# Splitting the first two MLP weight units ahead of the norm, with the chunk loops on ScalarE and GpSimd rotated and their last trip peeled

A Trainium2 kernel in raw Bass, reviewed for correctness before it was run.

## The reference

~~~python
import math
import jax, jax.numpy as jnp
from jax import lax
import numpy as np
D_MODEL = 1024
BATCH = 1
SEQ = 512
DEPTH = 2
CTX_LEN = 256
GRID_W = 64
N_EVEN = (DEPTH + 1) // 2
N_ODD = DEPTH // 2
EPS = 1e-6
N_MOD = 6
D_FF = 4 * D_MODEL
C_HYENA = D_MODEL // 2
HYENA_ORDER = 2
HYENA_SHORT_W = 3
N_BANDS = 16
FILTER_EMB = 1 + 2 * N_BANDS
FILTER_HIDDEN = 64
DECAY_MIN = math.log(100.0) / 1.5
DECAY_MAX = math.log(100.0) / 0.3
DIFF_HEAD_DIM = 64
DIFF_V_DIM = 2 * DIFF_HEAD_DIM
DIFF_HEADS = (D_MODEL // 2) // DIFF_V_DIM
C_DIFF = DIFF_HEADS * DIFF_V_DIM
QK_WIDTH = DIFF_HEADS * 2 * DIFF_HEAD_DIM
HY_WIDTH = 3 * C_HYENA
D_EVEN_IN = HY_WIDTH + 2 * QK_WIDTH + C_DIFF
EVEN_SPLITS = (HY_WIDTH, HY_WIDTH + QK_WIDTH, HY_WIDTH + 2 * QK_WIDTH)
KV_START = HY_WIDTH + QK_WIDTH
ROPE_AXIS = DIFF_HEAD_DIM // 2
ROPE_BASE = 10000.0
Q_BLOCK = 128
D_RNN = 1280
RG_BLOCKS = 16
RG_BS = D_RNN // RG_BLOCKS
RG_CONV_W = 4
RG_CONV_LEFT = 2
RG_C = 8.0
kernel_name = 'hybrid_hyena_diffattn_rglru_dit'
def rms_norm(x, g):
    xf = x.astype(jnp.float32)
    y = xf * lax.rsqrt(jnp.mean(xf * xf, axis=-1, keepdims=True) + EPS)
    return (y * g.astype(jnp.float32)).astype(x.dtype)
def modulate(x, g, shift, scale):
    return rms_norm(x, g) * (1.0 + scale) + shift
def ada_mod(cond, w, b, n):
    m = jax.nn.silu(cond) @ w[:, :n * D_MODEL] + b[:n * D_MODEL]
    return jnp.split(m, n, axis=-1)
def dw_conv(x, w, b, left):
    width, L = w.shape[0], x.shape[1]
    xp = jnp.pad(x, ((0, 0), (left, width - 1 - left), (0, 0)))
    return sum(w[j] * xp[:, j:j + L] for j in range(width)) + b
def sq_relu_mlp(x, w1, w2):
    return jnp.square(jax.nn.relu(x @ w1)) @ w2
def hyena_filters(L, w1, b1, w2, b2, w3, b3, freq, decay):
    t = jnp.arange(L, dtype=jnp.float32) / L
    bands = jnp.arange(1, N_BANDS + 1, dtype=jnp.float32)
    ang = 2.0 * math.pi * t[:, None] * bands
    feats = jnp.concatenate([t[:, None], jnp.cos(ang), jnp.sin(ang)], axis=-1)
    h = jnp.sin(freq * (feats @ w1 + b1))
    h = jnp.sin(freq * (h @ w2 + b2))
    h = (h @ w3 + b3).reshape(L, HYENA_ORDER, 2, C_HYENA)
    h = h * jnp.exp(-t[:, None, None, None] * jnp.abs(decay))
    hf, hb = h[:, :, 0], h[:, :, 1]
    return jnp.concatenate([hf, jnp.zeros_like(hf[:1]), hb[:0:-1]], axis=0)
def fft_long_conv(u, k_hat, bias):
    L = u.shape[1]
    U = jnp.fft.rfft(u.astype(jnp.float32), n=2 * L, axis=1)
    y = jnp.fft.irfft(U * k_hat, n=2 * L, axis=1)[:, :L]
    return (y + u * bias).astype(u.dtype)
def hyena_mix(u3, short_w, short_b, hy_bias, fparams):
    L = u3.shape[1]
    u3 = dw_conv(u3, short_w, short_b, 1)
    v, x1, x2 = jnp.split(u3, 3, axis=-1)
    k_hat = jnp.fft.rfft(hyena_filters(L, *fparams), axis=0)
    z = x1 * fft_long_conv(v, k_hat[:, 0], hy_bias[0])
    z = x2 * fft_long_conv(z, k_hat[:, 1], hy_bias[1])
    return z
def axial_rope(x, rows, cols):
    freqs = ROPE_BASE ** (-jnp.arange(0, ROPE_AXIS, 2, dtype=jnp.float32) / ROPE_AXIS)
    def rot(xa, pos):
        ang = pos[:, None] * freqs
        cos = jnp.cos(ang)[:, None, None, :]
        sin = jnp.sin(ang)[:, None, None, :]
        a1, a2 = jnp.split(xa, 2, axis=-1)
        return jnp.concatenate([a1 * cos - a2 * sin, a2 * cos + a1 * sin], axis=-1)
    out = jnp.concatenate([rot(x[..., :ROPE_AXIS], rows), rot(x[..., ROPE_AXIS:], cols)], axis=-1)
    return out.astype(x.dtype)
def diff_attend(q, k, v, lam):
    s = jnp.einsum('bqhjd,bkhjd->bhjqk', q, k).astype(jnp.float32) * (DIFF_HEAD_DIM ** -0.5)
    p = jax.nn.softmax(s, axis=-1)
    a = p[:, :, 0] - lam * p[:, :, 1]
    return jnp.einsum('bhqk,bkhe->bqhe', a.astype(v.dtype), v)
def diff_heads_out(o, subln_g, lam_init):
    B, L = o.shape[:2]
    return (rms_norm(o, subln_g) * (1.0 - lam_init)).reshape(B, L, C_DIFF)
def even_mixer(h_ctx, h_lat, rows, cols, w_in, w_out, short_w, short_b,
               f_w1, f_b1, f_w2, f_b2, f_w3, f_b3, f_freq, f_decay, hy_bias,
               lq1, lk1, lq2, lk2, subln_g, lam_init, ctx_out):
    B, L, _ = h_lat.shape
    Lc = h_ctx.shape[1]
    fparams = (f_w1, f_b1, f_w2, f_b2, f_w3, f_b3, f_freq, f_decay)
    lam = jnp.exp(jnp.sum(lq1 * lk1)) - jnp.exp(jnp.sum(lq2 * lk2)) + lam_init
    qk_shape = (DIFF_HEADS, 2, DIFF_HEAD_DIM)
    u_lat, q_lat, k_lat, v_lat = jnp.split(h_lat @ w_in, EVEN_SPLITS, axis=-1)
    q_lat = axial_rope(q_lat.reshape(B, L, *qk_shape), rows, cols)
    k_lat = axial_rope(k_lat.reshape(B, L, *qk_shape), rows, cols)
    v_lat = v_lat.reshape(B, L, DIFF_HEADS, DIFF_V_DIM)
    if ctx_out:
        u_ctx, q_ctx, k_ctx, v_ctx = jnp.split(h_ctx @ w_in, EVEN_SPLITS, axis=-1)
        q_ctx = q_ctx.reshape(B, Lc, *qk_shape)
    else:
        k_ctx, v_ctx = jnp.split(h_ctx @ w_in[:, KV_START:], 2, axis=-1)
    k_ctx = k_ctx.reshape(B, Lc, *qk_shape)
    v_ctx = v_ctx.reshape(B, Lc, DIFF_HEADS, DIFF_V_DIM)
    k_all = jnp.concatenate([k_lat, k_ctx], axis=1)
    v_all = jnp.concatenate([v_lat, v_ctx], axis=1)
    n_blk = L // Q_BLOCK
    q_blocks = jnp.moveaxis(q_lat.reshape(B, n_blk, Q_BLOCK, *qk_shape), 1, 0)
    o_lat = lax.map(lambda qb: diff_attend(qb, k_all, v_all, lam), q_blocks)
    o_lat = jnp.moveaxis(o_lat, 0, 1).reshape(B, L, DIFF_HEADS, DIFF_V_DIM)
    y_lat = jnp.concatenate([hyena_mix(u_lat, short_w, short_b, hy_bias, fparams),
                             diff_heads_out(o_lat, subln_g, lam_init)], axis=-1) @ w_out
    if not ctx_out:
        return None, y_lat
    o_ctx = diff_attend(q_ctx, k_ctx, v_ctx, lam)
    y_ctx = jnp.concatenate([hyena_mix(u_ctx, short_w, short_b, hy_bias, fparams),
                             diff_heads_out(o_ctx, subln_g, lam_init)], axis=-1) @ w_out
    return y_ctx, y_lat
def rglru_gates(xc, wa, ba, wx, bx, lam):
    B, L, _ = xc.shape
    xb = xc.reshape(B, L, RG_BLOCKS, RG_BS)
    r = jax.nn.sigmoid(jnp.einsum('blnc,ncd->blnd', xb, wa).reshape(B, L, D_RNN) + ba)
    i = jax.nn.sigmoid(jnp.einsum('blnc,ncd->blnd', xb, wx).reshape(B, L, D_RNN) + bx)
    log_a = -RG_C * r.astype(jnp.float32) * jax.nn.softplus(-lam.astype(jnp.float32))
    a = jnp.exp(log_a)
    b = jnp.sqrt(-jnp.expm1(2.0 * log_a)) * (i * xc).astype(jnp.float32)
    return a, b
def _combine(left, right):
    return (left[0] * right[0], right[0] * left[1] + right[1])
def linear_scan(a, b, h0):
    A, Bc = lax.associative_scan(_combine, (a, b), axis=1)
    return Bc if h0 is None else Bc + A * h0[:, None, :]
def odd_mixer(h_ctx, h_lat, w_in, w_out, conv_w, conv_b, wa, ba, wx, bx, lam, ctx_out):
    g_lat, x_lat = jnp.split(h_lat @ w_in, 2, axis=-1)
    if ctx_out:
        g_ctx, x_ctx = jnp.split(h_ctx @ w_in, 2, axis=-1)
    else:
        x_ctx = h_ctx @ w_in[:, D_RNN:]
    x_ctx = dw_conv(x_ctx, conv_w, conv_b, RG_CONV_LEFT)
    x_lat = dw_conv(x_lat, conv_w, conv_b, RG_CONV_LEFT)
    h_lat_dirs, h_ctx_dirs = [], []
    for d in range(2):
        flip = (lambda t: jnp.flip(t, axis=1)) if d == 1 else (lambda t: t)
        a_c, b_c = rglru_gates(flip(x_ctx), wa[d], ba[d], wx[d], bx[d], lam[d])
        h_c = linear_scan(a_c, b_c, None)
        a_l, b_l = rglru_gates(flip(x_lat), wa[d], ba[d], wx[d], bx[d], lam[d])
        h_lat_dirs.append(flip(linear_scan(a_l, b_l, h_c[:, -1])))
        if ctx_out:
            h_ctx_dirs.append(flip(h_c))
    y_lat = ((h_lat_dirs[0] + h_lat_dirs[1]).astype(g_lat.dtype) * jax.nn.gelu(g_lat)) @ w_out
    if not ctx_out:
        return None, y_lat
    y_ctx = ((h_ctx_dirs[0] + h_ctx_dirs[1]).astype(g_ctx.dtype) * jax.nn.gelu(g_ctx)) @ w_out
    return y_ctx, y_lat
def setup_inputs(seed: int = 0) -> dict:
    key = jax.random.key(seed)
    ks = iter(jax.random.split(key, 48))
    def nrm(shape, scale):
        return scale * jax.random.normal(next(ks), shape, jnp.float32)
    D = D_MODEL
    decay0 = jnp.linspace(DECAY_MIN, DECAY_MAX, C_HYENA, dtype=jnp.float32)
    a0 = jax.random.uniform(next(ks), (N_ODD, 2, D_RNN), jnp.float32, 0.9, 0.999)
    s0 = a0 ** (1.0 / RG_C)
    rg_lam = jnp.log(s0) - jnp.log1p(-s0)
    return {
        'x': nrm((BATCH, SEQ, D), 1.0),
        'c': nrm((BATCH, D), 1.0),
        'ctx': nrm((BATCH, CTX_LEN, D), 1.0),
        'c_ctx': nrm((D,), 1.0),
        'ada_w': nrm((DEPTH, D, N_MOD * D), 0.5 * D ** -0.5),
        'ada_b': nrm((DEPTH, N_MOD * D), 0.02),
        'norm1_g': 1.0 + nrm((DEPTH, D), 0.02),
        'norm2_g': 1.0 + nrm((DEPTH, D), 0.02),
        'mlp_w1': nrm((DEPTH, D, D_FF), D ** -0.5),
        'mlp_w2': nrm((DEPTH, D_FF, D), D_FF ** -0.5),
        'final_g': 1.0 + nrm((D,), 0.02),
        'ev_w_in': nrm((N_EVEN, D, D_EVEN_IN), D ** -0.5),
        'ev_w_out': nrm((N_EVEN, C_HYENA + C_DIFF, D), (C_HYENA + C_DIFF) ** -0.5),
        'hy_short_w': nrm((N_EVEN, HYENA_SHORT_W, HY_WIDTH), HYENA_SHORT_W ** -0.5),
        'hy_short_b': nrm((N_EVEN, HY_WIDTH), 0.02),
        'hy_f_w1': nrm((N_EVEN, FILTER_EMB, FILTER_HIDDEN), FILTER_EMB ** -0.5),
        'hy_f_b1': nrm((N_EVEN, FILTER_HIDDEN), 0.02),
        'hy_f_w2': nrm((N_EVEN, FILTER_HIDDEN, FILTER_HIDDEN), FILTER_HIDDEN ** -0.5),
        'hy_f_b2': nrm((N_EVEN, FILTER_HIDDEN), 0.02),
        'hy_f_w3': nrm((N_EVEN, FILTER_HIDDEN, HYENA_ORDER * 2 * C_HYENA), 0.05 * FILTER_HIDDEN ** -0.5),
        'hy_f_b3': nrm((N_EVEN, HYENA_ORDER * 2 * C_HYENA), 0.005),
        'hy_f_freq': 1.0 + nrm((N_EVEN, FILTER_HIDDEN), 0.1),
        'hy_f_decay': decay0 + nrm((N_EVEN, HYENA_ORDER, 2, C_HYENA), 0.1),
        'hy_bias': nrm((N_EVEN, HYENA_ORDER, C_HYENA), 1.0),
        'df_lq1': nrm((N_EVEN, DIFF_HEAD_DIM), 0.1),
        'df_lk1': nrm((N_EVEN, DIFF_HEAD_DIM), 0.1),
        'df_lq2': nrm((N_EVEN, DIFF_HEAD_DIM), 0.1),
        'df_lk2': nrm((N_EVEN, DIFF_HEAD_DIM), 0.1),
        'df_subln_g': 1.0 + nrm((N_EVEN, DIFF_V_DIM), 0.02),
        'od_w_in': nrm((N_ODD, D, 2 * D_RNN), D ** -0.5),
        'od_w_out': nrm((N_ODD, D_RNN, D), D_RNN ** -0.5),
        'rg_conv_w': nrm((N_ODD, RG_CONV_W, D_RNN), RG_CONV_W ** -0.5),
        'rg_conv_b': nrm((N_ODD, D_RNN), 0.02),
        'rg_wa': nrm((N_ODD, 2, RG_BLOCKS, RG_BS, RG_BS), RG_BS ** -0.5),
        'rg_ba': nrm((N_ODD, 2, D_RNN), 0.02),
        'rg_wx': nrm((N_ODD, 2, RG_BLOCKS, RG_BS, RG_BS), RG_BS ** -0.5),
        'rg_bx': nrm((N_ODD, 2, D_RNN), 0.02),
        'rg_lam': rg_lam,
    }
def reference(x, c, ctx, c_ctx, ada_w, ada_b, norm1_g, norm2_g, mlp_w1, mlp_w2, final_g,
              ev_w_in, ev_w_out, hy_short_w, hy_short_b, hy_f_w1, hy_f_b1, hy_f_w2, hy_f_b2,
              hy_f_w3, hy_f_b3, hy_f_freq, hy_f_decay, hy_bias, df_lq1, df_lk1, df_lq2, df_lk2,
              df_subln_g, od_w_in, od_w_out, rg_conv_w, rg_conv_b, rg_wa, rg_ba, rg_wx, rg_bx, rg_lam):
    B, L, _ = x.shape
    ROWS = L // GRID_W
    rows = jnp.repeat(jnp.arange(ROWS, dtype=jnp.float32), GRID_W)
    cols = jnp.tile(jnp.arange(GRID_W, dtype=jnp.float32), ROWS)
    c_lat = c[:, None, :]
    h_lat, h_ctx = x, ctx
    for i in range(DEPTH):
        last = i == DEPTH - 1
        j = i // 2
        sh1, sc1, g1, sh2, sc2, g2 = ada_mod(c_lat, ada_w[i], ada_b[i], N_MOD)
        if last:
            csh1, csc1 = ada_mod(c_ctx, ada_w[i], ada_b[i], 2)
        else:
            csh1, csc1, cg1, csh2, csc2, cg2 = ada_mod(c_ctx, ada_w[i], ada_b[i], N_MOD)
        n_lat = modulate(h_lat, norm1_g[i], sh1, sc1)
        n_ctx = modulate(h_ctx, norm1_g[i], csh1, csc1)
        if i % 2 == 0:
            y_ctx, y_lat = even_mixer(
                n_ctx, n_lat, rows, cols, ev_w_in[j], ev_w_out[j], hy_short_w[j], hy_short_b[j],
                hy_f_w1[j], hy_f_b1[j], hy_f_w2[j], hy_f_b2[j], hy_f_w3[j], hy_f_b3[j], hy_f_freq[j],
                hy_f_decay[j], hy_bias[j], df_lq1[j], df_lk1[j], df_lq2[j], df_lk2[j], df_subln_g[j],
                0.8 - 0.6 * math.exp(-0.3 * i), not last)
        else:
            y_ctx, y_lat = odd_mixer(
                n_ctx, n_lat, od_w_in[j], od_w_out[j], rg_conv_w[j], rg_conv_b[j],
                rg_wa[j], rg_ba[j], rg_wx[j], rg_bx[j], rg_lam[j], not last)
        h_lat = h_lat + g1 * y_lat
        h_lat = h_lat + g2 * sq_relu_mlp(modulate(h_lat, norm2_g[i], sh2, sc2), mlp_w1[i], mlp_w2[i])
        if not last:
            h_ctx = h_ctx + cg1 * y_ctx
            h_ctx = h_ctx + cg2 * sq_relu_mlp(modulate(h_ctx, norm2_g[i], csh2, csc2), mlp_w1[i], mlp_w2[i])
    return rms_norm(h_lat, final_g)
_drawn_inputs = setup_inputs
def setup_inputs(seed=0):
    import zlib
    import numpy as np
    out = dict(_drawn_inputs(seed))
    spreads = {}
    factors = {'norm1_g': 3.099,
     'norm2_g': 5.031,
     'final_g': 8.03,
     'hy_short_b': 5.288,
     'hy_f_b1': 8.0,
     'hy_f_b2': 8.0,
     'hy_f_freq': 7.057,
     'df_lq1': 58.464,
     'df_lk1': 64.0,
     'df_lq2': 3.787,
     'df_lk2': 4.992,
     'df_subln_g': 64.0,
     'rg_ba': 64.0,
     'rg_bx': 40.965,
     'rg_conv_b': 6.07}
    for name, (base, spread) in spreads.items():
        noise = np.random.default_rng([zlib.crc32(name.encode()), seed]).standard_normal(out[name].shape)
        drawn = base * np.exp(spread * noise) if base else spread * noise
        out[name] = __import__('jax').numpy.asarray(drawn.astype(out[name].dtype))
    for name, factor in factors.items():
        out[name] = (out[name] * factor).astype(out[name].dtype)
    return out
~~~

## The kernel before

This version passed the check below.

Parts that the change does not touch are left out, as marked.

~~~python
import math
from contextlib import ExitStack
import numpy as np
import concourse.bass as bass
from concourse import mybir
F32 = mybir.dt.float32
F32R = mybir.dt.float32r
ALU = mybir.AluOpType
ACT = mybir.ActivationFunctionType
AX = mybir.AxisListType
P = 128
D = 1024
KT = D // P
LAT, CTX = 512, 256
TOK = LAT + CTX
TT = TOK // P
LT, CT = LAT // P, CTX // P
EPS = 1e-6
CH = 512
CHT = CH // P
HEADS = 4
HD = 64
DFF = 4096
DR = 1280
RT = DR // P
RB = 80
NCHUNK = 4
WCOLS = 256
RING = 4
LAM_INIT = 0.8 - 0.6 * math.exp(-0.3 * 0)
ADA_BLOCKS = 6 * D // WCOLS
EVIN_COLS = (0, 1, 10, 11, 2, 3, 4, 5, 6, 7, 8, 9)
B_ADA0 = 0
B_EVIN = B_ADA0 + ADA_BLOCKS
B_EVOUT = B_EVIN + 12
B_MLP0 = B_EVOUT + 4
B_ODIN = B_MLP0 + 32
B_ODOUT = B_ODIN + 10
B_MLP1 = B_ODOUT + 8
BLOCKS = B_MLP1 + 32
U_EVIN = 0
U_EVOUT = U_EVIN + 24
U_MLP0 = U_EVOUT + 8
U_ODIN = U_MLP0 + 64
U_ODOUT = U_ODIN + 20
U_MLP1 = U_ODOUT + 8
ADA_PER_CHUNK = ADA_BLOCKS // NCHUNK
ADA_LOAD = (1, 4, 6, 8, 12, 14)
ADA_AFTER = (1, 3, 5, 9, 11, 13)
TILES = {}
_order = []
for _name, _n, _by in (("xt", KT, "a"), ("khat", 24, "a"), ("hyv", 4, "d"), ("v", 4, "a"), ("hyx", 8, "d"), ("qk", 8, "a"),
                       ("inv0", 4, "d"), ("inv1", 4, "d"), ("wout", KT, "d"),
                       ("mlp0", 0, "")):
    TILES[_name] = len(_order)
    _order += [_by] * _n
_order += (["a"] * 8 + ["d"] * 8) * NCHUNK
for _name, _n, _by in (("g", RT, "a"), ("x", RT, "d"), ("gates", 40, "a"), ("odout", KT, "d"), ("mlp1", 0, "")):
    TILES[_name] = len(_order)
    _order += [_by] * _n
_order += (["a"] * 8 + ["d"] * 8) * NCHUNK
TILES["out"] = len(_order)
_order += ["a"] * LT
UNIT_TILE = ([TILES["hyv"] + _j for _j in range(24)] + [TILES["wout"] + _j for _j in range(8)]
             + [TILES["mlp0"] + _j for _j in range(64)] + [TILES["g"] + _j for _j in range(20)]
             + [TILES["odout"] + _j for _j in range(8)] + [TILES["mlp1"] + _j for _j in range(64)])
LAST_UNIT = {}
for _b, _u, _n, _per in ((B_EVIN, U_EVIN, 12, 2), (B_EVOUT, U_EVOUT, 4, 2), (B_MLP0, U_MLP0, 32, 2),
                         (B_ODIN, U_ODIN, 10, 2), (B_ODOUT, U_ODOUT, 8, 1), (B_MLP1, U_MLP1, 32, 2)):
    for _j in range(_n):
        LAST_UNIT[_b + _j] = _u + _per * (_j + 1) - 1
FREED = []
_count = {"a": 0, "d": 0}
for _by in _order:
    _count[_by] += 1
    FREED.append((_by, _count[_by]))
ROWS = [
    [("ada_b0", 48), ("ada_b1", 48), ("c", 8), ("c_ctx", 8)],
    [("norm1_0", 8), ("norm1_1", 8), ("norm2_0", 8), ("norm2_1", 8), ("final", 8), ("short_w", 36), ("short_b", 12),
     ("subln", 1)],
    [("conv_w", 40), ("conv_b", 10), ("ba", 20), ("bx", 20), ("lam", 20)],
]
COL = {}
for _i, _rows in enumerate(ROWS):
    _at = 0
    for _name, _n in _rows:
        COL[_name] = (_i, _at, _n)
        _at += _n
CHUNK_T = 5
RECTS = []
PAIRS = []
for _b in range(8):
    _cuts = sorted({RB * _b, RB * (_b + 1)} | {128 * k for k in range(6) if RB * _b < 128 * k < RB * (_b + 1)})
    _parts = list(zip(_cuts[:-1], _cuts[1:]))
    for _r in _parts:
        for _c in _parts:
            RECTS.append((_b, _r[0], _r[1], _c[0], _c[1]))
            _pair = (_c[0] // 128, _r[0] // 128)
            if _pair not in PAIRS:
                PAIRS.append(_pair)
PAIRS.sort()
NP_ = len(PAIRS)
GATE_TILES = [(ch, d, m) for ch in range(2) for d in range(2) for m in range(CHUNK_T)]
GROUPS = [GATE_TILES[a:a + n] for q in range(4) for a, n in ((5 * q, 3), (5 * q + 3, 2))]
def constants():
    out = {}
    feats = []
    for n in (LAT, CTX):
        t = np.arange(n, dtype=np.float64) / n
        ang = 2.0 * np.pi * t[:, None] * np.arange(1, 17)
        feats.append(np.concatenate([t[:, None], np.cos(ang), np.sin(ang)], -1))
    out["k_feats"] = np.concatenate(feats, 0).T
    for n, s in ((LAT, "lat"), (CTX, "ctx")):
        t = np.arange(n)[:, None].astype(np.float64)
        k = np.arange(n)[None, :].astype(np.float64)
        whole = np.pi * t * (2 * k + 1) / (2 * n)
        half = np.pi * (2 * t + 1) * (2 * k + 1) / (4 * n)
        out["k_fil_" + s] = np.stack([np.cos(whole), np.sin(whole)]).reshape(2, n // P, P, n)
        out["k_con_" + s] = np.stack([np.cos(half), np.sin(half)]).reshape(2, n // P, P, n)
    out["k_negt"] = -np.concatenate([np.arange(LAT) / LAT, np.arange(CTX) / CTX]).reshape(TT, P).T
    freqs = 10000.0 ** (-np.arange(0, 32, 2) / 32.0)
    tok = np.arange(LAT)
    pos = {0: tok // 64, 1: tok % 64}
    cos, sin, swap = np.zeros((P, LAT)), np.zeros((P, LAT)), np.zeros((P, P))
    for r in range(P):
        d = r % 64
        ang = pos[d // 32] * freqs[d % 16]
        first = d % 32 < 16
        cos[r] = np.cos(ang)
        sin[r] = -np.sin(ang) if first else np.sin(ang)
        swap[r + 16 if first else r - 16, r] = 1.0
    out["k_cos"], out["k_sin"], out["k_swap"], out["k_ident"] = cos, sin, swap, np.eye(P)
    return {n: np.ascontiguousarray(a.astype(np.float32)) for n, a in out.items()}
def backbone(nc, A, out):
    C = {n: A[n] for n in A if n.startswith("k_")}
    with ExitStack() as ctx:
        def sb(name, shape, at=ctx, dt=F32):
            return at.enter_context(nc.sbuf_tensor(name, shape, dt))
        def sem(name):
            return ctx.enter_context(nc.semaphore(name))
        XT = sb("XT", [P, KT, TOK])
# ... lines 142 to 154 left out
        acc = ctx.enter_context(nc.psum_tensor("acc", [P, 2, 1024], F32))
        M = ctx.enter_context(nc.psum_tensor("M", [P, 4, 512], F32))
        Mf = M[:, :, :].rearrange("p a b -> p (a b)")
        with ExitStack() as s:
# ... lines 159 to 174 left out
            KS = 4
            kst = sb("kst", [P, KS, CH], s)
            aacc0 = sb("aacc0", [P, 2, WCOLS], s)
            arow = sb("arow", [2, WCOLS], s)
            with ExitStack() as s2:
                xin = sb("xin", [P, TT, D], s2)
            with ExitStack() as s2:
                hsum = sb("hsum", [P, TT, CH], s2)
                hdif = sb("hdif", [P, TT, CH], s2)
        with ExitStack() as s:
            vt = sb("vt", [P, TT, CH], s)
            qk = sb("qk", [P, 8, TOK], s)
            V = sb("V", [P, TT, CH], s)
            with ExitStack() as s2:
                xn = sb("xn", [P, 2, KT, TOK], s2, F32R)
                ws_e = sb("ws_e", [P, 2, 2, KT * P], s2, F32R)
# ... lines 191 to 194 left out
            with ExitStack() as s2:
                osb = sb("osb", [P, HEADS, TOK], s2)
                E = sb("E", [P, 4, TOK], s2)
# ... lines 198 to 205 left out
        with ExitStack() as s:
# ... lines 207 to 209 left out
            KR = 2
# ... lines 211 to 213 left out
            Y = sb("Y", [P, 2, TT, CH], s)
            Z = sb("Z", [P, 4, TOK], s)
            sb("keep_stats", [P, 4 * 48], s)
            x12 = sb("x12", [P, 8, TOK], s)
        with ExitStack() as s:
            mixr = sb("mixr", [P, 2, KT, TOK], s, F32R)
            sb("keep_osb2", [P, HEADS, TOK], s)
            ws_o = sb("ws_o", [P, 2, 2, KT * P], s, F32R)
        with ExitStack() as s:
            xm = sb("xm", [P, 2, KT, TOK], s, F32R)
            hT = sb("hT", [P, 2, 8, TOK], s, F32R)
# ... lines 225 to 227 left out
        with ExitStack() as s:
            gel = sb("gel", [P, RT, LAT], s)
            xc = sb("xc", [P, RT, TOK], s)
            with ExitStack() as s2:
                xo = sb("xo", [P, 2, KT, TOK], s2, F32R)
                ws_d = sb("ws_d", [P, 2, 2, KT * P], s2, F32R)
            with ExitStack() as s2:
                WG = sb("WG", [P, 2, 2, NP_, P], s2)
# ... lines 236 to 240 left out
                hctx = sb("hctx", [P, CTX], s2)
        with ExitStack() as s:
            sb("keep_gel", [P, RT, LAT], s)
            gelr = sb("gelr", [P, 2, RT, LAT], s, F32R)
            ws_g = sb("ws_g", [P, 2, 2, RT * P], s, F32R)
        with ExitStack() as s:
            xf = sb("xf", [P, KT, LAT], s)
            ot = sb("ot", [P, 2, D], s)
# ... lines 249 to 255 left out
        def unit_ws(u):
            for first, w in ((U_MLP1, ws_m), (U_ODOUT, ws_g), (U_ODIN, ws_d), (U_MLP0, ws_m), (U_EVOUT, ws_o),
                             (U_EVIN, ws_e)):
                if u >= first:
                    return w
        khat = nc.dram_tensor("khat", (2, TT, P, 2, CH), F32, kind="Internal").ap()
        wgd = nc.dram_tensor("wgd", (2, P, 2, 2, NP_, P), F32, kind="Internal").ap()
        x12d = nc.dram_tensor("x12d", (8, P, TOK), F32, kind="Internal").ap()
# ... lines 264 to 381 left out
        def _(sp):
# ... lines 383 to 449 left out
            def mlp_stream(b0, layer):
                if layer:
                    sp.wait_ge(wl_ready, U_MLP1)
                w1, w2 = A["mlp_w1"][layer], A["mlp_w2"][layer]
                w1c = w1.rearrange("(k p) (c n) -> c p k n", p=P, n=WCOLS)
                w2c = w2.rearrange("(c k p) n -> c p k n", p=P, k=KT)
                with sp.Fori(0, NCHUNK) as i:
                    for j in range(4):
                        load_block(b0 + j, w1c[bass.ds(i * 4 + j, 1)].rearrange("c p k n -> p (c k) n"), i, 16)
# ... lines 459 to 478 left out
        def _(pe):
# ... lines 480 to 688 left out
            for j in range(KT):
# ... lines 690 to 692 left out
                project(n, U_EVOUT + j, mixr, ready=(lambda k: mix_ready(0, k)) if j == 0 else None
                        ).then_inc(acc_full, 1)
            def mlp(u0, n0, layer, both):
                h0 = 32 * layer
                ada = 0
                with pe.Fori(0, NCHUNK) as i:
                    for j in range(16):
                        split(u0 + j, i, 16)
                        claim(n0 + j, i, 8)
                        ready = (lambda k: (h2_ready, i * 8 + h0 + k + 1)) if j == 8 else None
                        if j == 0:
                            ready = lambda k: stream_ready(1 + 2 * layer, k)
                        project(n0 + j, u0 + j, xm if j < 8 else hT, both=both, ready=ready).then_inc(acc_full, 1)
                        if layer == 0 and j - 2 in ADA_AFTER:
                            pe.wait_ge(ada_sum, i * ADA_PER_CHUNK + ADA_BLOCKS // 2 + ada + 1)
                            ada_columns(ada, aacc1, i).then_inc(ada1_summed, 1)
                            ada += 1
            sum_squares(2)
            mlp(U_MLP0, TILES["mlp0"], 0, True)
            sum_squares(6)
            for j in range(2 * RT):
# ... lines 714 to 740 left out
            sum_squares(7, both=False)
            mlp(U_MLP1, TILES["mlp1"], 1, False)
            sum_squares(11, both=False)
            pe.wait_ge(hi_ready, 5 * KT)
# ... lines 745 to 751 left out
        def _(act):
# ... lines 753 to 775 left out
            act.activation(lams[:, 0:2], lams[:, 0:2], ACT.Exp).then_inc(lam_exp, 1)
            def hi_unit(u, i=None, per=0):
                b, raw = unit_raw(u)
                w = unit_ws(u)
# ... lines 780 to 831 left out
                act.wait_ge(kst_out[i], 16 * (24 // KS))
            act.wait_ge(h_sumdif, 2 * TT)
            act.wait_ge(mod_ready, 1)
            act.wait_ge(acc_free["a"], FREED[TILES["khat"] + 23][1])
            hi_unit(U_EVIN)
            hi_unit(U_EVIN + 1)
            upper(0, xn, 0, 0)
            def take_turned_channels(dst, n0):
                for t in range(TT):
                    act.wait_ge(vt_full, n0 + t + 1)
                    act.activation(dst[:, t, :], M[:, t % 2, :], ACT.Copy).then_inc(vt_ready, 1)
            for j in range(24):
                n = TILES["hyv"] + j
                full(n)
                if j < 4 or 8 <= j < 16:
                    tap = j if j < 4 else j - 4
                    if 8 <= j < 12:
                        act.wait_ge(vt_ready, TT)
                    if 12 <= j < 16:
                        act.wait_ge(x_out[j % 4], 16)
                    act.activation(stg[:, j % 4, :], acc[:, n % 2, 0:TOK], ACT.Identity,
                                   scale=col("short_w", 12 + tap), bias=col("short_b", tap)).then_inc(u_mid, 1)
                elif j < 8:
                    act.activation(qk[:, j - 4, :], acc[:, n % 2, 0:TOK], ACT.Copy).then_inc(acc_free["a"], 1)
                else:
                    if j == 16:
                        act.wait_ge(vt_ready, 2 * TT)
                    act.activation(qk[:, j - 16, :], acc[:, n % 2, 0:TOK], ACT.Copy).then_inc(qk_ready, 1)
                    act.wait_ge(qk_ready, j - 15)
                    act.sem_inc(acc_free["a"], 1)
                if j + 2 < 24:
                    hi_unit(U_EVIN + j + 2)
                if j == 5:
                    take_turned_channels(vt, 0)
                if j == 9:
                    take_turned_channels(V, TT)
            act.wait_ge(rope_done, 8)
            def exps(u):
                for j in range(2):
                    g = 2 * u + j
                    a = 0 if u % TT < LT else LAT
                    act.wait_ge(nmx_ready, g + 1)
                    if g >= 4:
                        act.wait_ge(a_ready, (g - 4) // 2 + 1)
                    act.activation(E[:, g % 4, a:TOK], acc[:, j, a:TOK], ACT.Exp, bias=nmx[:, g:g + 1],
                                   scale=HD ** -0.5, accum_out=sm[:, g:g + 1]).then_inc(exp_done, 1)
            def take_turned(u):
                h, t = divmod(u, TT)
                k0 = 0 if t < LT else LT
                act.wait_ge(at_full, u + 1)
                if t == 0 and h >= 1:
                    act.wait_ge(o_full, h)
                src = Mf[:, 1024 + k0 * P:1024 + TOK].rearrange("p (k q) -> p k q", q=P)
                act.activation(aT[:, k0:TT, t * P:(t + 1) * P], src, ACT.Copy).then_inc(at_ready, 1)
            def head_root(h):
                act.wait_ge(oms_ready, h + 1)
                act.activation(rs[:, :], rs[:, :], ACT.Sqrt).then_inc(orms_ready, 1)
            for u in range(HEADS * TT + 1):
                if u < HEADS * TT:
                    exps(u)
                if u >= 1:
                    take_turned(u - 1)
                    if (u - 1) % TT == TT - 1:
                        h = (u - 1) // TT
                        act.wait_ge(o_full, h + 1)
                        act.activation(osb[:, h, :], Mf[:, 0:TOK], ACT.Copy).then_inc(o_copied, 1)
                        act.wait_ge(o_copied, h + 1)
                        act.activation(tmpA[:, h % 2, :], osb[:, h, :], ACT.Square).then_inc(osq_ready, 1)
                if u > TT and u % TT == 2:
                    head_root(u // TT - 1)
            head_root(HEADS - 1)
            take_turned_channels(vt, 2 * TT)
            act.wait_ge(acc_full, TILES["inv1"] + 4)
            for k in range(HEADS):
                act.wait_ge(acc_free["d"], FREED[TILES["inv1"] + k][1])
                act.activation(mixr[:, 0, k, :], Z[:, k, :], ACT.Copy).then_inc(mix_hi, 1)
            act.wait_ge(on_ready, HEADS)
            for k in range(HEADS):
                act.activation(mixr[:, 0, 4 + k, :], osb[:, k, :], ACT.Copy).then_inc(mix_hi, 1)
            for j in range(KT):
                hi_unit(U_EVOUT + j)
            def mlp(n0, r0, both):
                w = TOK if both else LAT
                u0 = U_MLP0 if both else U_MLP1
                with act.Fori(0, NCHUNK) as i:
                    hi_unit(u0, i)
                    hi_unit(u0 + 1, i)
                    for j in range(8):
                        full(n0 + j, i, 16)
                        if j >= 2:
                            act.wait_ge(h2_ready, i * 8 + r0 + j - 1)
                        act.activation(tmpA[:, j % 2, 0:w], acc[:, (n0 + j) % 2, 0:w], ACT.Relu).then_inc(rl_ready, 1)
                        act.wait_ge(rl_ready, i * 8 + r0 + j + 1)
                        act.sem_inc(acc_free["a"], 1)
                        act.activation(hT[:, 0, j, 0:w], tmpA[:, j % 2, 0:w], ACT.Square).then_inc(h_ready, 1)
                        hi_unit(u0 + j + 2, i)
                    for j in range(10, 16):
                        hi_unit(u0 + j, i)
            root(1)
            upper(1, xm, 0, 1)
            mlp(TILES["mlp0"], 0, True)
            hi_unit(U_ODIN)
            hi_unit(U_ODIN + 1)
            root(2)
            act.wait_ge(mod_ready, 2)
            upper(2, xo, 1, 0)
            for j in range(2 * RT):
                n = TILES["g"] + j
                full(n)
                if j < RT:
                    act.activation(gel[:, j, :], acc[:, n % 2, 0:LAT], ACT.Gelu_apprx_tanh
                                   ).then_inc(acc_free["a"], 1)
                else:
                    act.activation(xc[:, j - RT, :], acc[:, n % 2, 0:TOK], ACT.Identity,
                                   scale=col("conv_w", RT + j), bias=col("conv_b", j - RT)).then_inc(u_mid, 1)
                if j + 2 < 2 * RT:
                    hi_unit(U_ODIN + j + 2)
            n = TILES["gates"]
            for group in GROUPS:
                for ch, d, m in group:
                    x = GATE_TILES.index((ch, d, m))
                    v = d * RT + CHUNK_T * ch + m
                    if x >= CHUNK_T:
                        act.wait_ge(hh_ready, x - CHUNK_T + 1)
                    for dst, bias in ((Rg, 0), (Ig, 1)):
                        full(n)
                        act.activation(dst[:, x % CHUNK_T, :], acc[:, n % 2, 0:TOK], ACT.Tanh, scale=0.5,
                                       bias=gbias[:, bias, v:v + 1]).then_inc(acc_free["a"], 1)
                        n += 1
                    act.wait_ge(acc_free["a"], FREED[n - 1][1])
                    r = Rg[:, x % CHUNK_T, :]
                    act.activation(Tg[:, x % CHUNK_T, :], r, ACT.Tanh, scale=spl[:, 6, v:v + 1],
                                   bias=spl[:, 6, v:v + 1]).then_inc(tg_ready, 1)
                    if x >= 2:
                        act.wait_ge(bsq_ready, x - 1)
                    act.activation(a2[:, x % 2, :], r, ACT.Exp, scale=spl[:, 7, v:v + 1], bias=spl[:, 7, v:v + 1]
                                   ).then_inc(sig_ready, 1)
                    act.activation(r, r, ACT.Exp, scale=spl[:, 5, v:v + 1], bias=spl[:, 5, v:v + 1]
                                   ).then_inc(a_gate, 1)
                for ch, d, m in group:
                    x = GATE_TILES.index((ch, d, m))
                    act.wait_ge(bsq_ready, x + 1)
                    act.activation(Tg[:, x % CHUNK_T, :], Tg[:, x % CHUNK_T, :], ACT.Sqrt, scale=0.25
                                   ).then_inc(b_root, 1)
            for k in range(RT):
                act.wait_ge(hh_ready, 4 * CHUNK_T)
                act.wait_ge(yo_ready, RT)
                act.activation(gelr[:, 0, k, :], gel[:, k, :], ACT.Copy).then_inc(mix_hi, 1)
            for j in range(KT):
                hi_unit(U_ODOUT + j)
            root(3, both=False)
            upper(3, xm, 1, 1, both=False)
            mlp(TILES["mlp1"], 32, False)
            root(4, both=False)
            upper(4, xf, 1, 0, both=False, final=True)
            for t in range(LT):
                n = TILES["out"] + t
                full(n)
                if t >= 2:
                    act.wait_ge(ot_sent[t % 2], 16 * (t // 2))
                act.activation(ot[:, t % 2, :], acc[:, n % 2, :], ACT.Copy).then_inc(out_ready, 1)
                act.wait_ge(out_ready, t + 1)
                act.sem_inc(acc_free["a"], 1)
        @block.vector
        def _(dve):
            chain = [0]
            def link(ins):
                chain[0] += 1
                ins.then_inc(dve_chain, 1)
                dve.wait_ge(dve_chain, chain[0])
            def full(n, i=None, per=0):
                dve.wait_ge(acc_full, n + 1 if i is None else i * per + n + 1)
            dve.memset(ones[:, :], 1.0)
            dve.memset(h2aug[64:65, :], 1.0).then_inc(ones_set, 1)
            dve.wait_ge(cols_t, 1)
            for i in range(3):
                n = sum(x[1] for x in ROWS[i])
                last = dve.tensor_copy(cols[:, i, 0:n], M[:, 0, i * P:i * P + n])
            last.then_inc(cols_ready, 1)
            dve.wait_ge(cols_ready, 1)
            def squares(p, k, both=True, i=None):
                w = TOK if both else LAT
                def at(value, per):
                    return value if i is None else i * per + value
                if k == 0:
                    if p:
                        dve.wait_ge(sq_added, at(8 * p, 8))
                    dve.tensor_tensor(rs[:, 0:w], XT[:, 0, 0:w], XT[:, 0, 0:w], ALU.mult).then_inc(sq_added, 1)
                else:
                    dve.tensor_tensor(tmpB[:, k % 2, 0:w], XT[:, k, 0:w], XT[:, k, 0:w], ALU.mult).then_inc(sq_mul, 1)
                    dve.wait_ge(sq_mul, at(7 * p + k, 7))
                    dve.wait_ge(sq_added, at(8 * p + k, 8))
                    dve.tensor_tensor(rs[:, 0:w], rs[:, 0:w], tmpB[:, k % 2, 0:w], ALU.add).then_inc(sq_added, 1)
            def root(i, both=True):
                w = TOK if both else LAT
                dve.wait_ge(ss_full, i + 1)
                dve.tensor_scalar(rs[:, 0:w], Mf[:, 0:w], 1.0 / D, EPS, ALU.mult, ALU.add).then_inc(ms_ready, 1)
                dve.wait_ge(rms_ready, i + 1)
                link(dve.reciprocal(rs[:, 0:w], rs[:, 0:w]))
            for k in range(KT):
                dve.wait_ge(acc_free["a"], FREED[TILES["xt"] + k][1])
                squares(0, k)
            MAGIC = 1.5 * 2.0 ** 23
            C1 = 6.28125
            C2 = float(np.float32(np.round((2 * math.pi - C1) * 2 ** 21) / 2 ** 21))
            C3 = float(np.float32(2 * math.pi - C1 - C2))
            PI = float(np.nextafter(np.float32(math.pi), np.float32(0)))
            dve.wait_ge(ld_fil, 16 * 13)
            link(dve.scalar_tensor_tensor(decay[:, :], decay[:, :], -1.0, decay[:, :], ALU.mult, ALU.max))
            for i in range(2):
                dve.wait_ge(hid_mm, i + 1)
                if i == 1:
                    dve.wait_ge(hid_act, 1)
                x, kk = hid[:, 1, :], hid[:, 2, :]
                link(dve.tensor_scalar(x, Mf[0:64, 0:TOK], fvec[:, i:i + 1], fvec[:, 2:3], ALU.add, ALU.mult))
                link(dve.tensor_scalar(kk, x, 1.0 / (2 * math.pi), MAGIC, ALU.mult, ALU.add))
                link(dve.tensor_scalar(kk, kk, MAGIC, None, ALU.subtract))
                for cc in (C1, C2, C3):
                    link(dve.scalar_tensor_tensor(x, kk, -cc, x, ALU.mult, ALU.add))
                dve.tensor_scalar(x, x, PI, -PI, ALU.min, ALU.max).then_inc(hid_arg, 1)
            root(0)
            lam = colrange("lam", 0, 20)
            dve.scalar_tensor_tensor(spl[:, 0, :], lam, -1.0, lam, ALU.mult, ALU.max).then_inc(sp_in, 1)
            dve.wait_ge(sp_exp, 1)
            link(dve.tensor_scalar(spl[:, 2, :], spl[:, 1, :], 2.0, None, ALU.add))
            link(dve.reciprocal(spl[:, 3, :], spl[:, 2, :]))
            link(dve.tensor_tensor(spl[:, 1, :], spl[:, 1, :], spl[:, 3, :], ALU.mult))
            link(dve.tensor_tensor(spl[:, 2, :], spl[:, 1, :], spl[:, 1, :], ALU.mult))
            link(dve.memset(spl[:, 3, :], 1.0 / 21))
            for m in range(19, 0, -2):
                link(dve.tensor_tensor(spl[:, 3, :], spl[:, 3, :], spl[:, 2, :], ALU.mult))
                link(dve.tensor_scalar(spl[:, 3, :], spl[:, 3, :], 1.0 / m, None, ALU.add))
            link(dve.scalar_tensor_tensor(spl[:, 3, :], spl[:, 3, :], 2.0, spl[:, 1, :], ALU.mult, ALU.mult))
            link(dve.tensor_scalar(spl[:, 4, :], lam, -1.0, 0.0, ALU.mult, ALU.max))
            link(dve.tensor_tensor(spl[:, 4, :], spl[:, 4, :], spl[:, 3, :], ALU.add))
# ... lines 1067 to 1250 left out
            def mlp(n0, layer, both):
                by, k = FREED[n0 - 1]
                w = TOK if both else LAT
                h0 = 32 * layer
                with dve.Fori(0, NCHUNK) as i:
                    dve.wait_ge(acc_free["d"], i * 8 + k)
                    ada = 0
# ... lines 1258 to 1322 left out
                for ch, d, m in group:
                    x = GATE_TILES.index((ch, d, m))
                    s = x % CHUNK_T
                    t = CHUNK_T * ch + m
                    dve.wait_ge(b_root, x + 1)
                    dve.wait_ge(a_gate, x + 1)
                    link(dve.tensor_tensor(Ig[:, s, :], Ig[:, s, :], Tg[:, s, :], ALU.mult))
                    if d == 0:
                        link(dve.tensor_tensor_scan(hctx[:, :], Rg[:, s, LAT:TOK], Ig[:, s, LAT:TOK], 0.0,
                                                    ALU.mult, ALU.add))
                        dve.tensor_tensor_scan(hs[:, m, :], Rg[:, s, 0:LAT], Ig[:, s, 0:LAT],
                                               hctx[:, CTX - 1:CTX], ALU.mult, ALU.add).then_inc(hh_ready, 1)
                        dve.wait_ge(hh_ready, x + 1)
                    else:
                        link(dve.tensor_tensor_scan(hctx[:, ::-1], Rg[:, s, LAT:TOK][:, ::-1],
                                                    Ig[:, s, LAT:TOK][:, ::-1], 0.0, ALU.mult, ALU.add))
                        link(dve.tensor_tensor_scan(Tg[:, s, 0:LAT][:, ::-1], Rg[:, s, 0:LAT][:, ::-1],
                                                    Ig[:, s, 0:LAT][:, ::-1], hctx[:, 0:1], ALU.mult, ALU.add))
                        dve.tensor_tensor(hs[:, m, :], hs[:, m, :], Tg[:, s, 0:LAT], ALU.add).then_inc(hh_ready, 1)
                        dve.wait_ge(hh_ready, x + 1)
                        dve.tensor_tensor(gel[:, t, :], gel[:, t, :], hs[:, m, :], ALU.mult).then_inc(yo_ready, 1)
                        dve.wait_ge(yo_ready, CHUNK_T * ch + m + 1)
            for k in range(1, RT, 2):
                mix_lower(1, k, gel[:, k, :], gelr)
            for m in range(KT):
                residual(TILES["odout"] + m, m, 1, 16, False)
                dve.wait_ge(acc_free["d"], FREED[TILES["odout"] + m][1])
                squares(6, m, both=False)
            root(3, both=False)
            dve.wait_ge(acc_full, TILES["odout"] + KT)
            stream(3, xm, 1, 1, both=False)
            mlp(TILES["mlp1"], 1, False)
            root(4, both=False)
            stream(4, xf, 1, 0, both=False, final=True)
        @block.gpsimd
        def _(pool):
            def lo_unit(u, i=None):
                _, raw = unit_raw(u)
                w = unit_ws(u)
                kt = RT if w is ws_g else KT
                pool.wait_ge(wh_ready, u + 1 if i is None else i * 16 + u + 1)
                hi = w[:, u % 2, 0, 0:kt * P].rearrange("p (k n) -> p k n", k=kt)
                lo = w[:, u % 2, 1, 0:kt * P].rearrange("p (k n) -> p k n", k=kt)
                pool.tensor_tensor(lo, raw, hi.bitcast(F32), ALU.subtract).then_inc(wl_ready, 1)
            def lo_stream(i, dst, both=True):
                w = TOK if both else LAT
                for k in range(0, KT, 2):
                    pool.wait_ge(hi_ready, i * KT + k + 1)
                    pool.wait_ge(y_full, i * KT + k + 1)
                    pool.tensor_tensor(dst[:, 1, k, 0:w], tmpB[:, k % 2, 0:w], dst[:, 0, k, 0:w].bitcast(F32),
                                       ALU.subtract).then_inc(hl_ready, 1)
            for n in range(24):
                o, r = divmod(n, 12)
                f, part = divmod(r, 2)
                pool.wait_ge(kst_ready, n + 1)
                pool.dma_start(khat[o, f, :, part, :], kst[:, n % KS, :]).then_inc(kst_out[n % KS], 16)
            lo_unit(U_EVIN)
            lo_unit(U_EVIN + 1)
            lo_stream(0, xn)
            for j in range(2, 24):
                lo_unit(U_EVIN + j)
            pool.wait_ge(acc_full, TILES["qk"] + 8)
            pool.wait_ge(rope_done, 8)
            pool.memset(zero[:, :], 0.0).then_inc(wg_zero, 1)
            pool.wait_ge(wg_zero, 1)
            for ch in range(2):
                pool.dma_start(wgd[ch].rearrange("p d g n c -> p (d g n c)").rearrange("p (a b) -> p a b", a=4),
                               zero[:, :].rearrange("p (a b) -> p a b", a=1).broadcast_to([P, 4, NP_ * P])
                               ).then_inc(wg_built, 16)
            pool.wait_ge(wg_built, 32)
            for ch in range(2):
                for g, w in enumerate((A["rg_wa"], A["rg_wx"])):
                    for b, r0, r1, c0, c1 in RECTS:
                        p = PAIRS.index((c0 // P, r0 // P))
                        src = w[0, :, 8 * ch + b, r0 - RB * b:r1 - RB * b, c0 - RB * b:c1 - RB * b]
                        dst = wgd[ch, r0 % P:r0 % P + r1 - r0, :, g, p, c0 % P:c0 % P + c1 - c0]
                        pool.dma_start(dst, src.rearrange("d r c -> r d c")).then_inc(wg_built, 16)
            for k in range(0, KT, 2):
                pool.wait_ge(mix_hi, k + 1)
                src = Z[:, k, :] if k < 4 else osb[:, k - 4, :]
                pool.tensor_tensor(mixr[:, 1, k, :], src, mixr[:, 0, k, :].bitcast(F32), ALU.subtract
                                   ).then_inc(mix_lo, 1)
            for j in range(KT):
                lo_unit(U_EVOUT + j)
            lo_stream(1, xm)
            adas = A["ada_w"][1].rearrange("(k p) (c n) -> c p k n", p=P, n=WCOLS)
            with pool.Fori(0, NCHUNK) as i:
                for j in range(16):
                    lo_unit(U_MLP0 + j, i)
                    if j in ADA_LOAD:
                        x = ADA_LOAD.index(j)
                        pool.wait_ge(ada_used[0], i * ADA_PER_CHUNK + ADA_BLOCKS // 2 + x)
                        pool.dma_start(araw[:, :].rearrange("p (k n) -> p k n", k=KT),
                                       adas[bass.ds(i * ADA_PER_CHUNK + x, 1)].rearrange("c p k n -> p (c k) n")
                                       ).then_inc(ada_in, 16)
            pool.wait_ge(wl_ready, U_ODIN)
            pool.wait_ge(acc_full, TILES["g"])
            pool.wait_ge(ada_used[0], NCHUNK * ADA_PER_CHUNK + ADA_BLOCKS // 2)
            lo_unit(U_ODIN)
            lo_unit(U_ODIN + 1)
            lo_stream(2, xo)
            for j in range(2, 2 * RT):
                lo_unit(U_ODIN + j)
            for k in range(0, RT, 2):
                pool.wait_ge(mix_hi, KT + k + 1)
                pool.tensor_tensor(gelr[:, 1, k, :], gel[:, k, :], gelr[:, 0, k, :].bitcast(F32), ALU.subtract
                                   ).then_inc(mix_lo, 1)
            for j in range(KT):
                lo_unit(U_ODOUT + j)
            lo_stream(3, xm, both=False)
            with pool.Fori(0, NCHUNK) as i:
                for j in range(16):
                    lo_unit(U_MLP1 + j, i)
_OUT = (1, LAT, D)
def kernel(**inputs):
    import concourse.bacc as _bacc
    from concourse.bass_utils import run_bass_kernel_spmd as _run
    nc = _bacc.Bacc("TRN2", target_bir_lowering=False, num_devices=1)
    arrays, aps = {}, {}
    for name, a in {**inputs, **constants()}.items():
        a = np.ascontiguousarray(a)
        arrays[f"in_{name}"] = a
        aps[name] = nc.dram_tensor(f"in_{name}", a.shape, mybir.dt.from_np(a.dtype), kind="ExternalInput").ap()
    out = nc.dram_tensor("out_0", _OUT, F32, kind="ExternalOutput").ap()
    backbone(nc, aps, out)
    r = _run(nc, [arrays], core_ids=[0])
    return r.results[0]["out_0"]
~~~

## The change

Each MLP weight unit is split into an f32r high part on ScalarE and a low remainder on GpSimd before the tensor engine can use it. Units 0 and 1 used to be split only after the norm's `root` and `upper`, which left the first projections waiting. The change issues them right after the output-projection units, so they overlap with the norm. The chunk loops then handle units 2 to 17 per trip, the last two belonging to the next chunk, and a peeled last chunk stops at 15. The first layer-1 modulation load moves from unit 1 to unit 2, because unit 1 is no longer split in its own trip.

~~~diff
--- before.py
+++ after.py
@@ -44,9 +44,9 @@
 U_ODIN = U_MLP0 + 64
 U_ODOUT = U_ODIN + 20
 U_MLP1 = U_ODOUT + 8
 ADA_PER_CHUNK = ADA_BLOCKS // NCHUNK
-ADA_LOAD = (1, 4, 6, 8, 12, 14)
+ADA_LOAD = (2, 4, 6, 8, 12, 14)
 ADA_AFTER = (1, 3, 5, 9, 11, 13)
 TILES = {}
 _order = []
 for _name, _n, _by in (("xt", KT, "a"), ("khat", 24, "a"), ("hyv", 4, "d"), ("v", 4, "a"), ("hyx", 8, "d"), ("qk", 8, "a"),
@@ -912,11 +912,9 @@
                 hi_unit(U_EVOUT + j)
             def mlp(n0, r0, both):
                 w = TOK if both else LAT
                 u0 = U_MLP0 if both else U_MLP1
-                with act.Fori(0, NCHUNK) as i:
-                    hi_unit(u0, i)
-                    hi_unit(u0 + 1, i)
+                def chunk(i):
                     for j in range(8):
                         full(n0 + j, i, 16)
                         if j >= 2:
                             act.wait_ge(h2_ready, i * 8 + r0 + j - 1)
@@ -926,8 +924,15 @@
                         act.activation(hT[:, 0, j, 0:w], tmpA[:, j % 2, 0:w], ACT.Square).then_inc(h_ready, 1)
                         hi_unit(u0 + j + 2, i)
                     for j in range(10, 16):
                         hi_unit(u0 + j, i)
+                with act.Fori(0, NCHUNK - 1) as i:
+                    chunk(i)
+                    hi_unit(u0 + 16, i)
+                    hi_unit(u0 + 17, i)
+                chunk(NCHUNK - 1)
+            hi_unit(U_MLP0)
+            hi_unit(U_MLP0 + 1)
             root(1)
             upper(1, xm, 0, 1)
             mlp(TILES["mlp0"], 0, True)
             hi_unit(U_ODIN)
@@ -978,8 +983,10 @@
                 act.wait_ge(yo_ready, RT)
                 act.activation(gelr[:, 0, k, :], gel[:, k, :], ACT.Copy).then_inc(mix_hi, 1)
             for j in range(KT):
                 hi_unit(U_ODOUT + j)
+            hi_unit(U_MLP1)
+            hi_unit(U_MLP1 + 1)
             root(3, both=False)
             upper(3, xm, 1, 1, both=False)
             mlp(TILES["mlp1"], 32, False)
             root(4, both=False)
@@ -1403,19 +1410,24 @@
                 pool.tensor_tensor(mixr[:, 1, k, :], src, mixr[:, 0, k, :].bitcast(F32), ALU.subtract
                                    ).then_inc(mix_lo, 1)
             for j in range(KT):
                 lo_unit(U_EVOUT + j)
+            lo_unit(U_MLP0)
+            lo_unit(U_MLP0 + 1)
             lo_stream(1, xm)
             adas = A["ada_w"][1].rearrange("(k p) (c n) -> c p k n", p=P, n=WCOLS)
-            with pool.Fori(0, NCHUNK) as i:
-                for j in range(16):
+            def mlp0_units(i, to):
+                for j in range(2, to):
                     lo_unit(U_MLP0 + j, i)
                     if j in ADA_LOAD:
                         x = ADA_LOAD.index(j)
                         pool.wait_ge(ada_used[0], i * ADA_PER_CHUNK + ADA_BLOCKS // 2 + x)
                         pool.dma_start(araw[:, :].rearrange("p (k n) -> p k n", k=KT),
                                        adas[bass.ds(i * ADA_PER_CHUNK + x, 1)].rearrange("c p k n -> p (c k) n")
                                        ).then_inc(ada_in, 16)
+            with pool.Fori(0, NCHUNK - 1) as i:
+                mlp0_units(i, 18)
+            mlp0_units(NCHUNK - 1, 16)
             pool.wait_ge(wl_ready, U_ODIN)
             pool.wait_ge(acc_full, TILES["g"])
             pool.wait_ge(ada_used[0], NCHUNK * ADA_PER_CHUNK + ADA_BLOCKS // 2)
             lo_unit(U_ODIN)
@@ -1428,12 +1440,16 @@
                 pool.tensor_tensor(gelr[:, 1, k, :], gel[:, k, :], gelr[:, 0, k, :].bitcast(F32), ALU.subtract
                                    ).then_inc(mix_lo, 1)
             for j in range(KT):
                 lo_unit(U_ODOUT + j)
+            lo_unit(U_MLP1)
+            lo_unit(U_MLP1 + 1)
             lo_stream(3, xm, both=False)
-            with pool.Fori(0, NCHUNK) as i:
-                for j in range(16):
+            with pool.Fori(0, NCHUNK - 1) as i:
+                for j in range(2, 18):
                     lo_unit(U_MLP1 + j, i)
+            for j in range(2, 16):
+                lo_unit(U_MLP1 + j, NCHUNK - 1)
 _OUT = (1, LAT, D)
 def kernel(**inputs):
     import concourse.bacc as _bacc
     from concourse.bass_utils import run_bass_kernel_spmd as _run
~~~

## The check

The check is the build for the chip, then a run in the instruction-level simulator with its race detector on. The run must end, and the outputs must be finite and agree with the reference within bounds. The ways it can end:

A. it passes
B. a data race: two accesses to the same memory (SBUF, PSUM or DRAM) that nothing orders, a PSUM bank conflict among them
C. a semaphore race: a wait that different increments can meet, or an increment or clear that is not ordered with a wait and can change what the wait sees
D. deadlock or hang: instructions wait on each other for ever, whether the build finds the cycle, the simulator stops, or the run times out
E. NaN or inf turns up in an output or on the way
F. wrong values: finite, but they differ from the reference by more than the check allows
G. a read of memory that was never written or still holds another tile's data, or an access out of bounds
H. the build refuses the kernel: no space, an operand or instruction that the hardware rules do not allow, or a check of the builder such as low-precision accumulation
I. the chip stops the program with an error

## The review, before the run

**Counts.** ScalarE now emits 2 units, then 3 trips of 14 + 2, then 14, which is 64. GpSimd emits 2 + 3·16 + 14 = 64. `wh_ready` and `wl_ready` therefore still reach `U_ODIN` and the end of MLP1, and `pool.wait_ge(wl_ready, U_ODIN)` can be met. In `lo_unit`, u = U+16 on trip i waits for `i * 16 + u + 1`, the same value as unit 0 of trip i+1. The tensor engine's `split(u0 + j, i, 16)` is untouched.

**Slots.** U_MLP0 = 32 and U_MLP1 = 124 are both even, and 16 is even, so `u % 2` is the same at u+16. Sixteen units are 8 blocks, a multiple of RING = 4, so u+16 names the same ring slot. `UNIT_TILE` holds 64 tiles per MLP, so indices up to +17 exist. Apart from the two hoisted units, the order of splits on each engine is what it was.

**`ws_m` written earlier.** This is the main hazard, because in layer 1 unit U_MLP1 can be written while `project` still reads `gelr` and `ws_g`.
- MLP scope: `xm` takes 49152 bytes per partition and `hT` 49152. `ws_m` is allocated after them, at 98304 or higher from the scope base.
- Layer 0: `mixr` ends at 49152, `keep_osb2` at 61440 and `ws_o` at 77824. Nothing live overlaps.
- Layer 1: `keep_gel` ends at 20480, `gelr` at 61440 and `ws_g` at 81920. Nothing live overlaps.

**Older tenants of those bytes.** In layer 0, the Hyena and attention buffers are finished before the first `wout` tile, because that tile waits on `mix_ready` for every k. ScalarE has observed later `wout` tiles through its slot-reuse wait. GpSimd's `zero` is drained by `pool.wait_ge(wg_built, 32)`. In layer 1, the gate buffers that may lie there (`Rg`, `Ig`, `Tg`, `hs`) are retired by `act.wait_ge(hh_ready, 4 * CHUNK_T)` and `act.wait_ge(yo_ready, RT)`. The low half is written only after `wh_ready`.

**Deadlock around the hoist.** `hi_unit(U_MLP0 + 1)` should wait for tile `wout`+7. That tile needs vector residuals to free accumulators, but no `root` or `upper` on ScalarE. `sum_squares` follows it and needs only vector work. In layer 1, the sync engine waits for `wl_ready` ≥ U_MLP1, which `lo_unit(U_ODOUT + 7)` supplies just before the hoisted unit. There is no cycle. GpSimd's `lo_stream` starts slightly later, and nothing before it depends on it.

**Modulation loads.** Loads now sit at 2, 4, 6, 8, 12, 14 against uses after 1, 3, 5, 9, 11, 13. The body covers `range(2, to)`, so all six fire, and 16 and 17 are not in the tuple. The new pair (2, 1) has the same spacing as (4, 3). `hi_unit(u0 + 2)` runs in ScalarE's step 0, and the vector engine reaches its step 1 only after ScalarE's step 1. The load then waits for `ada_used[0]` ≥ 6i + 12, met by the previous chunk's last use, or for i = 0 by the twelfth layer-0 use. The tensor engine's wait after j = 3 is downstream of all this. `araw` still has one load in flight, and the first is issued later than before.

**Peeled trip.** `i` becomes the integer 3. The visible waits are plain arithmetic, and `bass.ds(3 * 6 + x, 1)` peaks at block 23 of 24. The other engines keep four trips, since loops are per engine and meet only through semaphores.

**Numerics, PSUM, shapes.** The operands and the operations on them are unchanged. Each unit is split once, from the same raw block.

**Least trust.** The hidden body of `hi_unit` and the three hidden allocations after `hT` deserve the least trust. A wait there tied to the norm would hang. The visible callers already use `hi_unit` with and without `i`, and the address argument leaves 16 KiB or more of clearance.

Chances: A 0.88, B 0.04, C 0.015, D 0.03, E 0.005, F 0.015, G 0.005, H 0.008, I 0.002.

Forecast: A

## The result

The version passed the check.

## An earlier try

An earlier version of this change deadlocked:

~~~text
DeadlockException: Deadlock detected!
simulate(): machine quiescent with 5 timeline(s) still parked — deadlock:
  core 0 I-11340: parked on SemWait { wait: SyncWait { sync_type: semaphore, id: 105, ant_name: Some("wl_ready"), wait_mode: sem_ge_reg, wait_value: None, wait_reg: Some("SP_tmp_285") }, receive_overhead_ns: 0 }
  core 0 I-11354: parked on SemWait { wait: SyncWait { sync_type: semaphore, id: 109, ant_name: Some("ada_sum"), wait_mode: sem_ge_reg, wait_value: None, wait_reg: Some("PE_tmp_3388") }, receive_overhead_ns: 12 }
  core 0 I-11396: parked on SemWait { wait: SyncWait { sync_type: semaphore, id: 106, ant_name: Some("ada_used_dve"), wait_mode: sem_ge_reg, wait_value: None, wait_reg: Some("Pool_tmp_10967") }, receive_overhead_ns: 8 }
  core 0 I-6881: parked on SemWait { wait: SyncWait { sync_type: semaphore, id: 131, ant_name: Some("acc_full"), wait_mode: sem_ge_reg, wait_value: None, wait_reg: Some("Activation_tmp_6878") }, receive_overhead_ns: 4 }
  core 0 I-9358: parked on SemWait { wait: SyncWait { sync_type: semaphore, id: 108, ant_name: Some("ada_in"), wait_mode: sem_ge_reg, wait_value: None, wait_reg: Some("DVE_tmp_9354") }, receive_overhead_ns: 11 }
[cut]
~~~

From that version to this one:

~~~diff
--- before.py
+++ after.py
@@ -39,19 +39,19 @@
 B_MLP1 = B_ODOUT + 8
 BLOCKS = B_MLP1 + 32
 U_EVIN = 0
 U_EVOUT = U_EVIN + 24
 U_MLP0 = U_EVOUT + 8
 U_ODIN = U_MLP0 + 64
 U_ODOUT = U_ODIN + 20
 U_MLP1 = U_ODOUT + 8
 ADA_PER_CHUNK = ADA_BLOCKS // NCHUNK
-ADA_LOAD = (1, 4, 6, 8, 12, 14)
+ADA_LOAD = (2, 4, 6, 8, 12, 14)
 ADA_AFTER = (1, 3, 5, 9, 11, 13)
 TILES = {}
 _order = []
 for _name, _n, _by in (("xt", KT, "a"), ("khat", 24, "a"), ("hyv", 4, "d"), ("v", 4, "a"), ("hyx", 8, "d"), ("qk", 8, "a"),
                        ("inv0", 4, "d"), ("inv1", 4, "d"), ("wout", KT, "d"),
                        ("mlp0", 0, "")):
     TILES[_name] = len(_order)
     _order += [_by] * _n
 _order += (["a"] * 8 + ["d"] * 8) * NCHUNK
@@ -924,21 +924,21 @@
                         act.activation(hT[:, 0, j, 0:w], tmpA[:, j % 2, 0:w], ACT.Square).then_inc(h_ready, 1)
                         hi_unit(u0 + j + 2, i)
                     for j in range(10, 16):
                         hi_unit(u0 + j, i)
                 with act.Fori(0, NCHUNK - 1) as i:
                     chunk(i)
                     hi_unit(u0 + 16, i)
                     hi_unit(u0 + 17, i)
                 chunk(NCHUNK - 1)
-            root(1)
             hi_unit(U_MLP0)
             hi_unit(U_MLP0 + 1)
+            root(1)
             upper(1, xm, 0, 1)
             mlp(TILES["mlp0"], 0, True)
             hi_unit(U_ODIN)
             hi_unit(U_ODIN + 1)
             root(2)
             act.wait_ge(mod_ready, 2)
             upper(2, xo, 1, 0)
             for j in range(2 * RT):
                 n = TILES["g"] + j
@@ -978,21 +978,21 @@
                     act.wait_ge(bsq_ready, x + 1)
                     act.activation(Tg[:, x % CHUNK_T, :], Tg[:, x % CHUNK_T, :], ACT.Sqrt, scale=0.25
                                    ).then_inc(b_root, 1)
             for k in range(RT):
                 act.wait_ge(hh_ready, 4 * CHUNK_T)
                 act.wait_ge(yo_ready, RT)
                 act.activation(gelr[:, 0, k, :], gel[:, k, :], ACT.Copy).then_inc(mix_hi, 1)
             for j in range(KT):
                 hi_unit(U_ODOUT + j)
-            root(3, both=False)
             hi_unit(U_MLP1)
             hi_unit(U_MLP1 + 1)
+            root(3, both=False)
             upper(3, xm, 1, 1, both=False)
             mlp(TILES["mlp1"], 32, False)
             root(4, both=False)
             upper(4, xf, 1, 0, both=False, final=True)
             for t in range(LT):
                 n = TILES["out"] + t
                 full(n)
                 if t >= 2:
                     act.wait_ge(ot_sent[t % 2], 16 * (t // 2))
~~~

## Which parts matter

Each of these was run through the same check:

- the change without its part at lines 48 to 48 (from `ADA_LOAD = (1, 4, 6, 8, 12, 14)`) of the kernel before: deadlocked ("DeadlockException: Deadlock detected! / simulate(): machine quiescent with 5 timeline(s) still parked — deadlock: /   core 0 I-11340: parked on SemWait { wait: SyncWait { sync_type: semaphore, id: 105, ant_name: Some("wl_ready"), wait_mode: sem_ge_reg, wait_value: None, wait_reg: Some("SP_tmp_285") }, receive_overhead_ns: 0 }")
- the change without its part at lines 930 to 930 (from `root(1)`) of the kernel before: deadlocked ("DeadlockException: Deadlock detected! / simulate(): machine quiescent with 22 timeline(s) still parked — deadlock: /   core 0 I-10427: parked on SemWait { wait: SyncWait { sync_type: semaphore, id: 104, ant_name: Some("wh_ready"), wait_mode: sem_ge_imm, wait_value: Some(33), wait_reg: None }, receive_overhead_ns: 35 }")

## Why

The change keeps the splitting of MLP weights paired across ScalarE and GpSimd, and keeps the number and order of units as it was. The places below carry that.

**The modulation loads.** GpSimd's body is now `for j in range(2, to)`, with `to` 18 or 16. It never meets j = 1, and 17 is not in `ADA_LOAD`. The tuple's first entry had to become an index that the body visits; here the tuple became `(2, 4, 6, 8, 12, 14)`. With the old first entry, load x = 0 is never issued.

In code order, GpSimd's trip 0 then reaches j = 4. There x = 1 and `pool.wait_ge(ada_used[0], ...)` asks for 0·6 + 12 + 1 = 13. The thirteenth use needs the load that j = 1 would have issued earlier on GpSimd. The vector engine waits for that load and GpSimd waits for its use, so each waits on the other.

The dump fits, with DVE on `ada_in`, Pool on `ada_used_dve`, PE on `ada_sum`, Activation on `acc_full` and SP on `wl_ready`. That `ada_used_dve` is `ada_used[0]`, and which lines PE and DVE stand on, are inferred. The run without only the tuple edit shows the same first parked line as the earlier try.

**The pairing of the hoisted units.** GpSimd runs `lo_unit(U_MLP0)` before `lo_stream(1, xm)`, and its wait is for 32 + 1 = 33. ScalarE must therefore split unit 32 before it enters work that depends on that `lo_stream` or on the tensor engine's MLP tiles.

The run without the part before `root(1)` parked on `wh_ready` with value 33. That place in the diff holds both the rotated loop and the two hoisted calls. Without the hoisted pair alone, ScalarE would stop at `full(n0 + j, i, 16)` at the latest, for a tile that needs unit 32. Without the whole block, ScalarE calls no `chunk` at all. The printed line does not separate these readings.

**Counts.** Each engine handles 2 + 3·16 + 14 = 64 units. For u = U + 16 in trip i, `lo_unit` waits for the same value as unit 0 of trip i + 1. If all four trips ran to 18, the last would split two units past the MLP and push `wh_ready` two too far (not run).

**Slots.** U_MLP0 = 32 and U_MLP1 = 124 are even, and 16 is even, so `u % 2` holds. Sixteen units are 8 blocks, a multiple of `RING = 4`. An odd number of units per trip would break that agreement, whereas the number of units hoisted does not affect it (not run).

**The early write to `ws_m`.** In layer 1, a split may now land while the operands of the last output-projection tile are being read. In layer 0, `mixr` ends at 49152 bytes per partition from the scope base and `ws_o` at 77824. In layer 1, `ws_g` ends at 81920. `xm` and `hT` together take 98304, and `ws_m` follows them, as far as the marked omissions let one infer. An allocation of `ws_m` before `hT` would have met `mixr`, `ws_o` or `ws_g` (not run). The race detector reported nothing in the passing run.

**Layer 1.** `sp.wait_ge(wl_ready, U_MLP1)` needs 124 low halves. `lo_unit(U_ODOUT + 7)` is the 124th and stands before the hoisted `lo_unit(U_MLP1)`, so the block load does not wait on what depends on it.

**Not settled.** The earlier try also ran `root(1)` and `root(3, both=False)` before the hoisted pairs. The run with the new order and the old tuple deadlocked too, so the order did not cure the hang. Whether the old order passes with the new tuple is not run. No run shows a time.

## On a chip

Nothing shown ran on a chip. The hoist puts more of GpSimd's two-input subtractions beside the norm's vector work, and the Trainium skill's SBUF page says that of a vector instruction with two SBUF inputs and a GpSimd instruction that reads SBUF, the one that starts first blocks the other on the shared port, so the gain in time stays open.

## The review in hindsight

The forecast was right. Two steps decided it. One was the count of 2 + 3·16 + 14 = 64 on both engines, with the wait for unit 16 equal to that for unit 0 of the next trip. The other was "The body covers `range(2, to)`, so all six fire, and 16 and 17 are not in the tuple." The second is the very condition that the earlier try broke, and the run with the old tuple confirms it.

The address argument for `ws_m` rested on printed shapes and agreed with the race detector's silence.

One modest gap remains. Least trust went to the body of `hi_unit` and to allocations that are left out. The runs show that two visible places hang when taken away: the first entry of `ADA_LOAD`, and ScalarE's block with the rotated loop and the hoisted pair. The review verified the first, by coverage and by spacing, but did not say that the old entry would hang. It did not work out that GpSimd's wait for 33 now stands before `lo_stream(1, xm)`, so that ScalarE must split unit 32 before any work of its own that needs that stream.

## What to carry to other kernels

When a loop is rotated so that its first iterations move out, list every side action keyed to the loop index and check that each index is still visited. An action tied to a departed index vanishes silently, and a consumer that needs it can wait for ever. When one engine's half of a producer and consumer pair moves ahead of other work, check whether the other engine's half must move ahead as well, and work out with numbers which increment the moved wait needs.
